# A change to a kernel

A Trainium2 kernel in raw Bass for eight cores. Each change is traced through the code before it is run; then its result is given, and at the end why.

## The inputs

From the reference program:

~~~python
D_MODEL = 2048
BATCH = 4
SEQ = 2048
DEPTH = 1
DEC_BATCH = 128
DEC_SEQ = 4
D_A = D_MODEL // 2
D_B = D_MODEL - D_A
DK = 128
H_A = D_A // DK
DV = D_A // H_A
CONV_W = 3
N_META = 16
CHUNK = 64
D_FF = -(-8 * D_MODEL // (3 * 256)) * 256
ALPHA = (2 * DEPTH) ** 0.25
BETA = (8 * DEPTH) ** -0.25
LN_EPS = 1e-5
RMS_EPS = 1e-6
N_IN = 2 * H_A * DK + 2 * H_A * DV + 3 * D_B
def setup_inputs(seed: int = 0) -> dict:
    key = jax.random.key(seed)
    ks = jax.random.split(key, 24)
    nrm = lambda i, shape: jax.random.normal(ks[i], shape, jnp.float32)
    col_scale = jnp.concatenate([
        jnp.ones((2 * H_A * DK,)),
        jnp.full((H_A * DV,), BETA),
        jnp.ones((H_A * DV + 2 * D_B,)),
        jnp.full((D_B,), BETA),
    ]).astype(jnp.float32)
    return {
        "x_prompt": nrm(0, (BATCH, SEQ, D_MODEL)),
        "x_sample": nrm(1, (DEC_BATCH, DEC_SEQ, D_MODEL)),
        "state_hgrn": 0.5 * nrm(2, (DEPTH, DEC_BATCH, H_A, DK, DV)),
        "state_conv": nrm(3, (DEPTH, DEC_BATCH, CONV_W - 1, D_B)),
        "meta_tokens": nrm(4, (N_META, D_MODEL)),
        "ln0_g": 1.0 + 0.02 * nrm(5, (D_MODEL,)),
        "ln0_b": 0.02 * nrm(6, (D_MODEL,)),
        "w_in": nrm(7, (DEPTH, D_MODEL, N_IN)) * D_MODEL ** -0.5 * col_scale,
        "b_f": 0.1 * nrm(8, (DEPTH, H_A * DK)),
        "lb_param": 0.1 * nrm(9, (DEPTH + 1, H_A * DK)),
        "gnorm_g": 1.0 + 0.02 * nrm(10, (DEPTH, H_A * DV)),
        "conv_w": nrm(11, (DEPTH, CONV_W, D_B)) * CONV_W ** -0.5,
        "w_o": nrm(12, (DEPTH, D_MODEL, D_MODEL)) * D_MODEL ** -0.5 * BETA,
        "ln1_g": 1.0 + 0.02 * nrm(13, (DEPTH, D_MODEL)),
        "ln1_b": 0.02 * nrm(14, (DEPTH, D_MODEL)),
        "w_gate": nrm(15, (DEPTH, D_MODEL, D_FF)) * D_MODEL ** -0.5,
        "w_up": nrm(16, (DEPTH, D_MODEL, D_FF)) * D_MODEL ** -0.5,
        "w_down": nrm(17, (DEPTH, D_FF, D_MODEL)) * D_FF ** -0.5 * BETA,
        "ln2_g": 1.0 + 0.02 * nrm(18, (DEPTH, D_MODEL)),
        "ln2_b": 0.02 * nrm(19, (DEPTH, D_MODEL)),
    }
~~~

## The kernel

This version passes the check below. Parts that the changes do not touch are left out, as marked.

~~~python
import os
import numpy as np
from contextlib import ExitStack
import concourse.bass as bass
import concourse.mybir as mybir
from concourse.bass_utils import run_bass_kernel_spmd
F32 = mybir.dt.float32
BF16 = mybir.dt.bfloat16
AF = mybir.ActivationFunctionType
ALU = mybir.AluOpType
D = 2048
KC = 16
NH = 8
# ... lines 14 to 18 left out
TO = 1090
OC = 2
SC = 1026
TP = 1040
NSLOT = 3
# ... lines 24 to 30 stand in the diff
C_ID = 0
C_MASK = 128
C_SMASK = 256
C_SEL = 320
C_FLAG = 336
C_ONES = 337
NCONST = 337 + 128
NLN = 18
NFG = 11
# ... lines 40 to 52 left out
class Sig:
    def __init__(self, sem, keys, step=1):
        self.sem = sem
        self.at = {k: step * (i + 1) for i, k in enumerate(keys)}
    def part(self, first, n):
# ... lines 58 to 63 stand in the diff
        units.append(("col", 256, "w_in", 1024 + 256 * u))
    for u in range(4):
        units.append(("col", 256, "w_in", 2048 + 256 * u))
    for H in range(2):
        for i in range(4):
            h = 4 * H + i
            units.append(("col", 128, "w_in", 1024 + 128 * h))
            units.append(("col", 128, "w_in", 128 * h))
        for u in range(2):
            units.append(("col", 256, "w_in", 2048 + 512 * H + 256 * u))
        for u in range(2):
            units.append(("col", 256, "w_in", 3072 + 512 * H + 256 * u))
        for j in range(4 * H, 4 * H + 4):
            units.append(("col", 128, "w_in", 5120 + 128 * j))
            units.append(("col", 128, "w_in", 6144 + 128 * j))
# ... lines 79 to 90 stand in the diff
U_H = [8, 32]
U_WO = 56
U_F = 64
U_GROWN = 66
GROWN_ORDER = [3, 4, 0, 1, 2]
def unit_slot(u):
    return u % NSLOT if u < U_GROWN else GROWN_ORDER[(u - U_GROWN) % 5]
def unit_uses():
    fills, last, out = {}, {}, []
# ... lines 100 to 103 left out
        last[s] = u
    return out
UNIT_USES = unit_uses()
def build_nc():
    nc = bass.Bass("TRN2", target_bir_lowering=False)
    def din(name, shape):
        return nc.dram_tensor(name, shape, F32, kind="ExternalInput").ap()
    def dout(name, shape):
        return nc.dram_tensor(name, shape, F32, kind="ExternalOutput").ap()
    xo = din("xo", [1024, D]); xs = din("xs", [66, D]); xp = din("xp", [TP, D])
    sh = din("sh", [16, NH, 128, 128]); scin_d = din("sc", [32, 1024])
# ... lines 115 to 125 left out
    with es:
        def sb(name, shape, dt=F32):
            return es.enter_context(nc.sbuf_tensor(name, shape, dt))
        arA = sb("arA", [128, KC * TO], BF16)
# ... lines 130 to 133 left out
        misc = sb("misc", [128, 5120], F32)
# ... lines 135 to 146 left out
        C2s = sb("C2s", [128, NH, 16], F32)
        mvs = sb("mvs", [128, 9, 2], F32)
        stt_ = [sb("stt%d" % i, [128, 4, 6], F32) for i in range(4)]
        mv_ = [sb("mv%d" % i, [128, 2], F32) for i in range(4)]
        sm_ = [sb("sm%d" % i, [128, 4], F32) for i in range(4)]
        ulast = sb("ulast", [128, 8, 2], F32)
        ps = es.enter_context(nc.psum_tensor("ps", [128, 8, 512], F32))
# ... lines 154 to 157 left out
        hT = xnT
# ... lines 159 to 169 left out
        g2 = arC[:, DOFF:DOFF + 4 * TO].rearrange("p (h t) -> p h t", h=4)
        EOFF = DOFF + 4360
        tt = [arC[:, EOFF + i * TO:EOFF + (i + 1) * TO] for i in range(4)]
        katok = tt[0][:, 0:512].bitcast(BF16).rearrange("p (h k) -> p h k", h=NH)
        tmpS = tt[3][:, 0:1024].rearrange("p (h v) -> p h v", h=NH)
        resid = [arC[:, 2048 * j:2048 * (j + 1)] for j in range(8)] + [rsamp[:]]
        Sin = [misc[:, 512 * i:512 * (i + 1)].rearrange("p (h v) -> p h v", h=4) for i in range(4)]
# ... lines 177 to 185 stand in the diff
        gsq = misc[:, 3584:4096]
        gon = misc[:, 4096:4608]
        scT = misc[:, 4608:4864].rearrange("p (j s) -> p j s", j=8)
        ulast_s = misc[:, 4864:5120].rearrange("p (j s) -> p j s", j=8)
        grs = rsamp[:, 0:512]
# ... lines 191 to 197 left out
        cout2 = misc[:2, 2560:3584]
# ... lines 199 to 201 left out
        sel = cst[:, C_SEL:C_SEL + 16]
        flag = cst[:, C_FLAG:C_FLAG + 1]
        ones = cst[:, C_ONES:C_ONES + 128]
        bfneg = cols[:, 0:8]; oml = cols[:, 8:16]; omlf = cols[:, 16:24]; gn = cols[:, 24:32]
        cw = cols[:, 32:56].rearrange("p (j i) -> p j i", i=3)
        noml = cols[:, 56:64]
        g0c = cols[:, 64:80]; b0c = cols[:, 80:96]; g1c = cols[:, 96:112]; b1c = cols[:, 112:128]
# ... lines 209 to 215 stand in the diff
            if kind == "col":
                return flat[:, 0:KC * width].rearrange("p (k c) -> p k c", k=KC)
            return flat.rearrange("p (k c) -> p k c", k=2)
        def sem(name):
            return es.enter_context(nc.semaphore(name))
        def sig(name, keys, step=1):
            return Sig(sem(name), list(keys), step)
        heads = range(NH)
        hh2 = [(h, f) for h in range(NH) for f in range(2)]
        gla9 = [(H, c) for H in range(2) for c in range(9)]
        gla8 = [(H, c) for H in range(2) for c in range(8)]
        samp = [(H, j) for H in range(2) for j in range(16)]
        bar = sem("bar")
        ld_cst = sem("ld_cst"); ld_vec = sem("ld_vec"); ld_sc = sem("ld_sc")
        vec_t = sem("vec_t"); vec_c = sem("vec_c"); lb_d = sem("lb_d"); lb_a = sem("lb_a"); omlf_d = sem("omlf_d")
# ... lines 231 to 237 stand in the diff
        pz_b = sig("pz_b", heads); pz_d = sig("pz_d", heads); pz_e = sig("pz_e", heads)
        pz_ka = sig("pz_ka", heads); pz_c = sig("pz_c", heads)
        pv_fm = sig("pv_fm", range(18)); pv_ev = sig("pv_ev", range(18))
        ps_t = sig("ps_t", range(9)); ps_ka = sig("ps_ka", range(9)); ps_kv = sig("ps_kv", range(9))
        ps_tm = sig("ps_tm", range(9)); ps_S = sig("ps_S", range(9))
        z_fm = sig("z_fm", heads); q_fm = sig("q_fm", heads)
        z_sg = sig("z_sg", hh2); z_ln = sig("z_ln", hh2); z_b = sig("z_b", hh2); z_d = sig("z_d", hh2)
        z_e = sig("z_e", hh2); z_ka = sig("z_ka", hh2); q_si = sig("q_si", hh2); q_e = sig("q_e", hh2)
        q_a = sig("q_a", hh2); q_eb = sig("q_eb", hh2); q_b = sig("q_b", hh2)
        v_fm = sig("v_fm", gla9); v_ev = sig("v_ev", gla9)
        g_fm = sig("g_fm", heads); g_si = sig("g_si", heads); g_mg = sig("g_mg", heads)
# ... lines 249 to 255 left out
        a_tm = sig("a_tm", gla8); a_S = sig("a_S", gla8); a_r = sig("a_r", gla9); a_lg = sig("a_lg", gla9)
        a_rs = sig("a_rs", gla9); a_on = sig("a_on", gla9); a_out = sig("a_out", gla9)
        a_si = sig("a_si", range(2)); a_ks = sig("a_ks", range(2))
        st_sp = sem("st_sp")
        ld_si = [sem("ld_si%d" % i) for i in range(4)]
        si_b = sig("si_b", samp); si_o = sig("si_o", samp)
        f_t1 = sem("f_t1"); f_c1 = sem("f_c1"); f_t2 = sem("f_t2"); f_c2 = sem("f_c2"); st_c = sem("st_c")
        ld_A = sem("ld_A"); ld_B = sem("ld_B"); ln_sc = sig("ln_sc", range(2))
        ld_r = [sem("ld_r%d" % i) for i in range(9)]
        r_n = sig("r_n", range(9)); r_g = sig("r_g", range(9)); r_b = sig("r_b", range(9))
# ... lines 266 to 279 stand in the diff
            unit_done[u] = (pz_fm, 2 * u + 1)
            unit_done[U_V + u] = (pv_fm, 9 * (u // 2) + 8)
        for H in range(2):
            for i in range(4):
                unit_done[U_H[H] + 2 * i] = (z_fm, 4 * H + i)
                unit_done[U_H[H] + 2 * i + 1] = (q_fm, 4 * H + i)
                unit_done[U_H[H] + 12 + 3 * i] = (c_fm, 4 * H + i)
                unit_done[U_H[H] + 13 + 3 * i] = (x_fm, 4 * H + i)
                unit_done[U_H[H] + 14 + 3 * i] = (b_fm, 4 * H + i)
            for i in range(2):
                unit_done[U_H[H] + 8 + i] = (v_fm, (H, 8))
# ... lines 291 to 301 stand in the diff
        def w_wait(e, u):
            e.wait_ge(w_ld[unit_slot(u)], 16 * (UNIT_USES[u][0] + 1))
        xsrc = [xp[c0:c0 + R, :] for c0, R in PRE_TILES] + [xo[128 * j:128 * (j + 1), :] for j in range(8)] + [xs[:, :]]
        rsrc = [xo[128 * j:128 * (j + 1), :] for j in range(8)] + [xs[0:64, :]]
        ydst = [y_own[128 * j:128 * (j + 1), :] for j in range(8)] + [y_samp[:, :]]
        def tensor_program(e):
            def fm(wv, cb, xT, groups, banks):
                ins = None
                for k in range(KC):
                    for gi, (c0, c1) in enumerate(groups):
# ... lines 312 to 327 left out
            def ln0_T(t):
                e.wait_ge(ln_xn.sem, ln_xn.at[t])
# ... lines 330 to 347 left out
            for h in range(NH):
                u = h // 2
                w_wait(e, u)
                if h > 0:
                    e.wait_ge(pz_sg.sem, pz_sg.at[h - 1])
                fm(unit_view(u), 128 * (h % 2), xnT_pre, PRE_GROUPS, [0, 1, 2]).then_inc(pz_fm.sem)
# ... lines 354 to 358 left out
            for half in range(2):
                for ti, (c0, R) in enumerate(PRE_TILES):
                    n = 9 * half + ti
                    if ti == 0:
                        w_wait(e, U_V + 2 * half)
                        w_wait(e, U_V + 2 * half + 1)
                    if n >= 3:
                        e.wait_ge(pv_ev.sem, pv_ev.at[n - 3])
                    v_tile([unit_view(U_V + 2 * half), unit_view(U_V + 2 * half + 1)], xnT_pre, c0, R, n % 3).then_inc(pv_fm.sem)
# ... lines 368 to 385 left out
            barrier(e, 1)
# ... lines 387 to 464 left out
            for H in range(2):
                b = U_H[H]
                for i in range(4):
                    h = 4 * H + i
                    w_wait(e, b + 2 * i)
# ... lines 470 to 474 left out
                    fm(unit_view(b + 2 * i), 0, xnT, OWN_GROUPS, [0, 1, 2]).then_inc(z_fm.sem)
                    w_wait(e, b + 2 * i + 1)
                    if i > 0:
                        e.wait_ge(q_si.sem, q_si.at[(h - 1, 1)])
                    fm(unit_view(b + 2 * i + 1), 0, xnT, OWN_GROUPS, [3, 4, 5]).then_inc(q_fm.sem)
                w_wait(e, b + 8)
                w_wait(e, b + 9)
                for ti, (c0, R) in enumerate(OWN_TILES):
                    if ti >= 2:
                        e.wait_ge(v_ev.sem, v_ev.at[(H, ti - 2)])
                    v_tile([unit_view(b + 8), unit_view(b + 9)], xnT, c0, R, 6 + ti % 2).then_inc(v_fm.sem)
                for i in range(4):
                    h = 4 * H + i
                    if i % 2 == 0:
                        w_wait(e, b + 10 + i // 2)
# ... lines 490 to 495 left out
                    fm(unit_view(b + 10 + i // 2), 128 * (i % 2), xnT, OWN_GROUPS, [0, 1, 2] if i % 2 == 0 else [3, 4, 5]).then_inc(g_fm.sem)
# ... lines 497 to 499 left out
                for jj in range(4):
                    j = 4 * H + jj
                    w_wait(e, b + 12 + 3 * jj)
                    if jj > 0:
                        e.wait_ge(b_y.sem, b_y.at[j - 1])
                    fm(unit_view(b + 12 + 3 * jj), 0, xnT, OWN_GROUPS, [0, 1, 2]).then_inc(c_fm.sem)
                    gla_piece(H, 3 * jj + 1)
                    w_wait(e, b + 13 + 3 * jj)
                    e.wait_ge(c_ev.sem, c_ev.at[j])
                    fm(unit_view(b + 13 + 3 * jj), 0, xnT, OWN_GROUPS, [0, 1, 2]).then_inc(x_fm.sem)
                    gla_piece(H, 3 * jj + 2)
                    w_wait(e, b + 14 + 3 * jj)
                    e.wait_ge(x_u.sem, x_u.at[j])
                    fm(unit_view(b + 14 + 3 * jj), 0, xnT, OWN_GROUPS, [0, 1, 2]).then_inc(b_fm.sem)
# ... lines 514 to 523 left out
            barrier(e, 2)
            for n in range(8):
                w_wait(e, U_WO + n)
# ... lines 527 to 536 left out
            for t, (c0, R) in enumerate(OWN_TILES):
                e.wait_ge(n_xn.sem, n_xn.at[t])
                if t >= 2:
                    e.wait_ge(n_ea.sem, n_ea.at[t - 2])
                    e.wait_ge(n_ed.sem, n_ed.at[t - 2])
                ln_transposes(resid[t], R, 4 * (t % 2)).then_inc(n_T.sem)
            barrier(e, 3)
            def samp_kv(j):
                e.wait_ge(u_km.sem, u_km.at[j])
                if j > 0:
                    e.wait_ge(u_S.sem, u_S.at[j - 1])
                for h in range(NH):
# ... lines 549 to 589 stand in the diff
            def rstd(sm, mv, R, mv_sig, lg_sig, rs_sig, t):
                e.wait_ge(mv_sig.sem, mv_sig.at[t])
                act(sm[:R, 2:3], mv[:R, 1:2], AF.Ln, bias=LN_EPS).then_inc(lg_sig.sem)
                e.wait_ge(lg_sig.sem, lg_sig.at[t])
                act(sm[:R, 0:1], sm[:R, 2:3], AF.Exp, scale=-0.5).then_inc(rs_sig.sem)
            def ln0_norm(t):
                q, R = t % 4, LN_ROWS[t]
                xt = xst[ln_slot(t)]
                rstd(sm_[q], mv_[q], R, ln_mv, ln_lg, ln_rs, t)
                e.wait_ge(ln_nb.sem, ln_nb.at[t])
                act(xt[:R], xt[:R], AF.Identity, scale=sm_[q][:R, 0:1], bias=sm_[q][:R, 1:2]).then_inc(ln_xn.sem)
            def ln_evac(dstT, pieces, b0, gc, bc):
                ins = None
                for kb in range(KC):
                    if (kb // 4) % 2 == 0:
                        for (r0, nr, c0) in pieces:
                            o = (kb % 4) * 128 + r0
                            ins = act(dstT[:, kb, c0:c0 + nr], ps[:, b0 + kb // 4, o:o + nr], AF.Identity,
                                      scale=gc[:, kb:kb + 1], bias=bc[:, kb:kb + 1])
# ... lines 609 to 624 left out
            act(scT.rearrange("p j s -> p (j s)"), ps[:, 0, 0:256], AF.Copy).then_inc(sct_a)
# ... lines 626 to 631 left out
            for h in range(NH):
# ... lines 633 to 643 left out
                act(tt[1][:, 16:TP], tt[0][:, 16:TP], AF.Ln, scale=nomlf[:, h:h + 1], bias=1.0).then_inc(pz_ln.sem)
                e.wait_ge(pz_d.sem, pz_d.at[h])
                act(tt[3][:, 0:TP], tt[1][:, 0:TP], AF.Exp, scale=-1.0).then_inc(pz_e.sem)
# ... lines 647 to 655 left out
            for half in range(2):
                for ti, (c0, R) in enumerate(PRE_TILES):
                    n = 9 * half + ti
                    e.wait_ge(pv_fm.sem, pv_fm.at[n])
                    act(v_pre[:R, ti, 512 * half:512 * half + 512], ps[:R, n % 3, 0:512], AF.Copy).then_inc(pv_ev.sem)
                    if half == 1:
# ... lines 662 to 666 left out
                        act(katok[:R].rearrange("p h k -> p (h k)"), psb[:R, 3, 0:1024], AF.Copy).then_inc(ps_ka.sem)
            barrier(e, 1)
            def split_evac(dst, banks, h, func, done, **kw):
                act(dst[:, 0:512], ps[:, banks[0], 0:512], func, **kw)
                act(dst[:, 512:514], ps[:, banks[1], 0:2], func, **kw).then_inc(done.sem)
                act(dst[:, 514:1024], ps[:, banks[1], 2:512], func, **kw)
                act(dst[:, 1024:1090], ps[:, banks[2], 0:66], func, **kw).then_inc(done.sem)
            def head(H, i):
# ... lines 675 to 679 left out
                for hf, (a0, a1) in enumerate(HALVES):
                    e.wait_ge(z_sg.sem, z_sg.at[(h, hf)])
                    act(tt[1][:, a0:a1], tt[0][:, a0:a1], AF.Ln, scale=noml[:, h:h + 1], bias=1.0).then_inc(z_ln.sem)
# ... lines 683 to 690 left out
                    act(tt[3][:, a0:a1], tt[1][:, a0:a1], AF.Exp, scale=-1.0).then_inc(z_e.sem)
# ... lines 692 to 694 left out
                for hf, (a0, a1) in enumerate(HALVES):
                    act(tt[3][:, a0:a1], tt[1][:, a0:a1], AF.Exp).then_inc(q_e.sem)
                    e.wait_ge(q_a.sem, q_a.at[(h, hf)])
                    act(tt[3][:, a0:a1], tt[2][:, a0:a1], AF.Exp).then_inc(q_eb.sem)
            def state_copy(H, c):
# ... lines 700 to 703 left out
                act(Sb[:, hs, :], Sf[:, hs, :], AF.Copy).then_inc(s_cp.sem)
            def piece_A(H, c):
# ... lines 706 to 709 left out
                act(gkatok[q][:R, :, :].rearrange("p h k -> p (h k)"), psb[:R, 3, 0:512], AF.Copy).then_inc(a_gk.sem)
# ... lines 711 to 716 left out
            def piece_C(H, c):
# ... lines 718 to 721 left out
                act(grs[:, 0:ncol], ps[:, 4, 0:ncol], AF.Ln, scale=1.0 / 128.0, bias=RMS_EPS).then_inc(a_lg.sem)
                e.wait_ge(a_lg.sem, a_lg.at[(H, c)])
                act(grs[:, 0:ncol], grs[:, 0:ncol], AF.Exp, scale=-0.5).then_inc(a_rs.sem)
            def samp_copy(H, j):
                sl, n = j % 4, 16 * H + j
                e.wait_ge(ld_si[sl], 16 * (n // 4 + 1))
                if n >= 4:
                    e.wait_ge(si_o.sem, n - 3)
                act(Sjb[sl], Sin[sl], AF.Copy).then_inc(si_b.sem)
# ... lines 731 to 756 left out
            for H in range(2):
                for i in range(4):
                    head(H, i)
                for ti, (c0, R) in enumerate(OWN_TILES):
                    e.wait_ge(v_fm.sem, v_fm.at[(H, ti)])
                    act(v_tok[:R, ti, 0:512], ps[:R, 6 + ti % 2, 0:512], AF.Copy).then_inc(v_ev.sem)
# ... lines 763 to 770 left out
                for jj in range(4):
# ... lines 772 to 782 left out
                    act(ulast_s[:, j, :].rearrange("p (s t) -> p s t", t=2),
                        tt[2][:, 0:96].rearrange("p (s t) -> p s t", t=6)[:, :, 4:6], AF.Copy).then_inc(x_ul.sem)
                    gla_piece(H, 3 * jj + 3)
            e.wait_ge(f_t1, 1)
            act(cout2, ps[:2, 0:2, :].rearrange("p b c -> p (b c)"), AF.Copy).then_inc(f_c1)
            e.wait_ge(f_t2, 1)
            act(cout, ps[:32, 2:4, :].rearrange("p b c -> p (b c)"), AF.Copy).then_inc(f_c2)
            barrier(e, 2)
            for t, (c0, R) in enumerate(OWN_TILES):
                e.wait_ge(ld_r[t], 16)
                act(resid[t][:R], resid[t][:R], AF.Identity, scale=mvs[:R, t, 0:1], bias=mvs[:R, t, 1:2]).then_inc(r_n.sem)
            for t in range(10):
                if t < 9:
# ... lines 796 to 798 left out
                    act(resid[t][:R], resid[t][:R], AF.Identity, scale=sm_[q][:R, 0:1], bias=sm_[q][:R, 1:2]).then_inc(n_xn.sem)
                if t > 0:
                    c0, R = OWN_TILES[t - 1]
                    e.wait_ge(n_T.sem, n_T.at[t - 1])
                    ln_evac(hT, [(0, R, c0)], 4 * ((t - 1) % 2), g1c, b1c).then_inc(n_ea.sem)
            barrier(e, 3)
            def silu_gate(m):
                n = H_GROUPS[m % 3][1] - H_GROUPS[m % 3][0]
                e.wait_ge(f_gu.sem, f_gu.at[m])
                if m >= 2:
                    e.wait_ge(f_ac.sem, f_ac.at[m - 2])
                act(sgt[m % 2][:, 0:n], ps[:, 0 if m % 2 == 0 else 2, 0:n], AF.Silu).then_inc(f_sg.sem)
            for m in range(12 * NFG):
                silu_gate(m)
# ... lines 813 to 820 stand in the diff
            def scalar(out, in0, s1, op0, s2=None, op1=None):
                if op1 is None:
                    return e.tensor_scalar(out=out, in0=in0, scalar1=s1, scalar2=None, op0=op0)
                return e.tensor_scalar(out=out, in0=in0, scalar1=s1, scalar2=s2, op0=op0, op1=op1)
            def fused(out, in0, s, in1, op0, op1):
                return e.scalar_tensor_tensor(out=out, in0=in0, scalar=s, in1=in1, op0=op0, op1=op1)
            def stats(src, R, q, t, bn_sig, mv_sig):
                for i in range(4):
                    ins = e.bn_stats(out=stt_[q][:R, i, :], in_=src[:R, i * 512:(i + 1) * 512])
                ins.then_inc(bn_sig.sem)
                e.wait_ge(bn_sig.sem, bn_sig.at[t])
                e.bn_aggr(out=mv_[q][:R, :], in_=stt_[q][:R].rearrange("p a b -> p (a b)")).then_inc(mv_sig.sem)
            def neg_mean(R, q, t, mv_sig, rs_sig, nb_sig):
                e.wait_ge(mv_sig.sem, mv_sig.at[t])
                e.wait_ge(rs_sig.sem, rs_sig.at[t])
                fused(sm_[q][:R, 1:2], mv_[q][:R, 0:1], -1.0, sm_[q][:R, 0:1], ALU.mult, ALU.mult).then_inc(nb_sig.sem)
            def ln0_stats(t):
# ... lines 838 to 841 left out
                if t >= 9:
                    e.wait_ge(ln_nb.sem, ln_nb.at[t])
# ... lines 844 to 883 left out
            for h in range(NH):
# ... lines 885 to 890 left out
                e.tensor_tensor_scan(out=tt[2][:, 0:TP], data0=mask_pre[:, :], data1=tt[1][:, 0:TP],
                                     initial=0.0, op0=ALU.mult, op1=ALU.add).then_inc(pz_b.sem)
# ... lines 893 to 896 left out
                tensor(d3, b3, b3[:, :, 64:65].broadcast_to([128, 8, 128]), ALU.subtract).then_inc(pz_d.sem)
# ... lines 898 to 904 left out
            for ti, (c0, R) in enumerate(PRE_TILES):
# ... lines 906 to 914 left out
                tensor(tmpS, pv, C1p[:, :, ti:ti + 1].broadcast_to([128, NH, 128]), ALU.mult).then_inc(ps_tm.sem)
                e.wait_ge(ps_tm.sem, ps_tm.at[ti])
                tensor(Sf[:], Sf[:], tmpS, ALU.add).then_inc(ps_S.sem)
            barrier(e, 1)
            def head(H, i):
                h = 4 * H + i
                for hf, (a0, a1) in enumerate(HALVES):
# ... lines 922 to 925 left out
                    e.tensor_tensor_scan(out=tt[2][:, a0:a1], data0=mask_own[:, a0:a1], data1=tt[1][:, a0:a1], initial=0.0,
                                         op0=ALU.mult, op1=ALU.add).then_inc(z_b.sem)
# ... lines 928 to 936 left out
                    tensor(do, bo, bo[:, :, 64:65].broadcast_to([128, 4, 128]), ALU.subtract).then_inc(z_d.sem)
                    e.wait_ge(z_e.sem, z_e.at[(h, hf)])
                    fused(ka[:, i, a0:a1], tt[0][:, a0:a1], oml[:, h:h + 1], tt[3][:, a0:a1], ALU.mult, ALU.mult).then_inc(z_ka.sem)
                for hf, (a0, a1) in enumerate(HALVES):
                    e.wait_ge(q_si.sem, q_si.at[(h, hf)])
                    e.wait_ge(q_e.sem, q_e.at[(h, hf)])
                    tensor(qa[:, i, a0:a1], tt[0][:, a0:a1], tt[3][:, a0:a1], ALU.mult).then_inc(q_a.sem)
                    e.wait_ge(q_eb.sem, q_eb.at[(h, hf)])
                    tensor(qb[:, i, a0:a1], tt[0][:, a0:a1], tt[3][:, a0:a1], ALU.mult).then_inc(q_b.sem)
            def piece_A(H, c):
# ... lines 947 to 950 left out
                if c < 8:
                    tensor(gATm[q][:, :, :], ps[:, 4, :].rearrange("p (h t) -> p h t", h=4),
                           maskT.rearrange("p (o t) -> p o t", o=1).broadcast_to([128, 4, 128]), ALU.mult).then_inc(a_m.sem)
                else:
                    e.wait_ge(a_o.sem, a_o.at[(H, 7)])
                    tensor(gATm[0][:64, :, 0:64], ps[:64, 4, 0:256].rearrange("p (h t) -> p h t", h=4),
                           smask[:64, :].rearrange("p (o t) -> p o t", o=1).broadcast_to([64, 4, 64]), ALU.mult).then_inc(a_m.sem)
            def piece_B(H, c):
# ... lines 959 to 962 left out
                tensor(Sf[:, hs, :], Sf[:, hs, :], C2o[:, hs, c:c + 1].broadcast_to([128, 4, 128]), ALU.mult).then_inc(a_sm.sem)
                e.wait_ge(a_kv.sem, a_kv.at[(H, c)])
                tensor(gtmp[:, :, :], ps[:, 7, :].rearrange("p (h v) -> p h v", h=4),
                       C1o[:, hs, c:c + 1].broadcast_to([128, 4, 128]), ALU.mult).then_inc(a_tm.sem)
                e.wait_ge(a_tm.sem, a_tm.at[(H, c)])
                tensor(Sf[:, hs, :], Sf[:, hs, :], gtmp[:, :, :], ALU.add).then_inc(a_S.sem)
# ... lines 969 to 999 left out
            for H in range(2):
# ... lines 1001 to 1008 left out
                for jj in range(4):
# ... lines 1010 to 1028 left out
                    fused(cv[:, 0:1024], U[:, 1:1025], cw[:, j, 1:2], cv[:, 0:1024], ALU.mult, ALU.add).then_inc(x_t2.sem)
# ... lines 1030 to 1033 left out
                    fused(cvs, Us[:, :, 1:5], cw[:, j, 1:2], cvs, ALU.mult, ALU.add).then_inc(x_s1.sem)
                    e.wait_ge(x_s1.sem, x_s1.at[j])
                    fused(cvs, Us[:, :, 0:4], cw[:, j, 0:1], cvs, ALU.mult, ALU.add).then_inc(x_cv.sem)
# ... lines 1037 to 1043 left out
            barrier(e, 2)
            def scale_ln(k):
                e.wait_ge(ld_A, 16 * (k + 1))
                scalar(lnA, lnA, ALPHA, ALU.mult)
                e.wait_ge(ld_B, 16 * (k + 1))
                scalar(lnB, lnB, ALPHA, ALU.mult).then_inc(ln_sc.sem)
            scale_ln(0)
            e.wait_ge(ln_sc.sem, ln_sc.at[0])
            for t, (c0, R) in enumerate(OWN_TILES):
                rt = resid[t]
                e.wait_ge(r_n.sem, r_n.at[t])
                tensor(rt[:R], rt[:R], lnA[:R], ALU.mult).then_inc(r_g.sem)
                e.wait_ge(r_g.sem, r_g.at[t])
                tensor(rt[:R], rt[:R], lnB[:R], ALU.add).then_inc(r_b.sem)
            scale_ln(1)
            e.wait_ge(r_b.sem, r_b.at[8])
            for m in range(72):
                n, t = m // 9, m % 9
                R = OWN_TILES[t][1]
                rs = resid[t][:R, 256 * n:256 * (n + 1)]
                e.wait_ge(wo_fm.sem, wo_fm.at[m])
                tensor(rs, rs, ps[:R, m % 4, 0:256], ALU.add).then_inc(wo_ad.sem)
            e.wait_ge(ln_sc.sem, ln_sc.at[1])
            for t in range(10):
                if t < 9:
                    q, R = t % 4, OWN_TILES[t][1]
                    e.wait_ge(wo_ad.sem, wo_ad.at[63 + t])
                    stats(resid[t], R, q, t, n_bn, n_mv)
                    neg_mean(R, q, t, n_mv, n_rs, n_nb)
                if t > 0:
                    c0, R = OWN_TILES[t - 1]
                    rt = resid[t - 1]
                    e.wait_ge(n_T.sem, n_T.at[t - 1])
                    ln_evac(hT, [(0, R, c0)], 4 * ((t - 1) % 2), g1c, b1c).then_inc(n_ed.sem)
# ... lines 1078 to 1123 stand in the diff
                    kind, width, name, o = UNITS[u]
                    fills, last = UNIT_USES[u]
                    if last is not None:
                        done, key = unit_done[last]
                        e.wait_ge(done.sem, done.at[key])
                    src = mats[name][:, o:o + width] if kind == "col" else mats[name][o:o + 256, :]
                    e.dma_start(out=unit_view(u), in_=src.rearrange("(k p) c -> p k c", p=128)).then_inc(w_ld[unit_slot(u)], 16)
# ... lines 1131 to 1140 left out
            for t, (c0, R) in enumerate(OWN_TILES):
                e.wait_ge(n_g.sem, n_g.at[t])
                if t == 0:
                    e.wait_ge(ln_sc.sem, ln_sc.at[1])
                e.tensor_tensor(out=resid[t][:R], in0=resid[t][:R], in1=lnB[:R], op=ALU.add).then_inc(n_b.sem)
# ... lines 1146 to 1152 stand in the diff
            for t in range(NLN):
                before = ln_prev_in_slot(t)
                if before:
                    e.wait_ge(ln_T.sem, ln_T.at[before[-1]])
                e.dma_start(out=xst[ln_slot(t)][:LN_ROWS[t]], in_=xsrc[t]).then_inc(ld_x[ln_slot(t)], 16)
            barrier(e, 1)
            for H in range(2):
                for j in range(16):
# ... lines 1161 to 1166 left out
                    e.dma_start(out=Sin[j % 4], in_=sh[j, 4 * H:4 * H + 4].rearrange("h k v -> k h v")).then_inc(ld_si[j % 4], 16)
# ... lines 1168 to 1173 left out
            barrier(e, 2)
            e.dma_start(out=lnA, in_=ln0_g.partition_broadcast(128)).then_inc(ld_A, 16)
            e.dma_start(out=lnB, in_=ln0_b.partition_broadcast(128)).then_inc(ld_B, 16)
            for t, (c0, R) in enumerate(OWN_TILES):
                e.dma_start(out=resid[t][:R], in_=rsrc[t]).then_inc(ld_r[t], 16)
            e.wait_ge(r_b.sem, r_b.at[8])
            e.dma_start(out=lnA, in_=ln1_g.partition_broadcast(128)).then_inc(ld_A, 16)
# ... lines 1181 to 1205 stand in the diff
                tensor_program(e)
            @block.scalar
            def _(e):
                scalar_program(e)
            @block.vector
# ... lines 1211 to 1231 left out
def kernel(x_prompt, x_sample, state_hgrn, state_conv, meta_tokens, ln0_g, ln0_b,
# ... lines 1233 to 1244 left out
    for c in range(8):
        seq, half = c // 2, c % 2
# ... lines 1247 to 1267 left out
    R = res.results
# ... lines 1269 to 1274 left out
    for c in range(8):
        seq, half = c // 2, c % 2
# ... lines 1277 to 1284 left out
~~~

## The check

Each version is built for the chip and then run in the instruction-level simulator with its race detector on. The run must end, and the outputs must be finite and agree with the reference within bounds. A version can fail by a data race, a semaphore race, a deadlock, NaN or inf, wrong values, a read of memory that it has not written, or a refusal by the build. The simulator fills memory that was never written with NaN and refuses most reads of bytes that still belong to an earlier tile. The race detector takes semaphore waits and drains, with what follows from them, as order. Queue order serves between TensorE's matmuls and transposes, except in the row-tile case below; on another engine it does not order a compute instruction's write after an earlier compute instruction's read, whatever the distance. It also counts as data races, when nothing orders them, two engines on one PSUM bank and 32-partition quadrant, reads included; two matmuls from different row tiles of one tiling mode into one bank and quadrant; and two Pool instructions in which different Q7 cores both read or both write the same 16 partitions, the cores being counted from each operand's start partition. A wait on an engine's compute instruction covers its earlier compute instructions. Most reads of SBUF or PSUM bytes last written under another tensor's name are refused, padding included.

## Change 1, to the kernel above

~~~diff
--- before.py
+++ after.py
@@ -24,7 +24,7 @@
 SLOTW = 4096
 OWN_GROUPS = [(0, 512), (512, 1024), (1024, 1090)]
 PRE_GROUPS = [(0, 512), (512, 1024), (1024, 1040)]
-H_GROUPS = [(2, 514), (514, 1026), (1026, 1090)]
+H_GROUPS = [(2, 365), (365, 728), (728, 1090)]
 OWN_TILES = [(OC + 128 * j, 128) for j in range(8)] + [(SC, 64)]
 PRE_TILES = [(0, 16)] + [(16 + 128 * j, 128) for j in range(8)]
 HALVES = [(0, 514), (514, TO)]
@@ -58,6 +58,24 @@
         p = Sig(self.sem, ())
         p.at = {i: self.at[first + i] for i in range(n)}
         return p
+def ffn_steps():
+    steps = [("gu", 0, 0), ("gu", 0, 1)]
+    for g in range(1, NFG):
+        steps.append(("gu", g, 0))
+        if g < NFG - 1:
+            steps.append(("dn", g - 1, 0))
+        steps.append(("gu", g, 1))
+    steps.append(("dn", NFG - 1, 0))
+    return steps
+FFN_STEPS = ffn_steps()
+LN2_PARTS = [[(0, 2048)]] * 8 + [[(0, 1024), (1024, 2048)]]
+N_DN = 36 * (NFG - 1)
+def dn_first(g):
+    return 36 * g if g < NFG - 1 else 36 * (NFG - 2)
+def dn_tile(x, last):
+    return (x % 4, x // 4) if last else (x // 9, x % 9)
+def dn_bank(m):
+    return 4 + m % 2 if m < 72 else 4 + m % 4
 def weight_units():
     units = []
     for u in range(4):
@@ -79,12 +97,14 @@
             units.append(("col", 128, "w_in", 4096 + 128 * j))
     for n in range(8):
         units.append(("col", 256, "w_o", 256 * n))
-    for g in range(NFG):
-        for u in range(2):
+    for kind, g, u in FFN_STEPS:
+        if kind == "gu":
             units.append(("col", 256, "w_gate", 512 * g + 256 * u))
             units.append(("col", 256, "w_up", 512 * g + 256 * u))
-        for u in range(2):
-            units.append(("row", 2048, "w_down", 512 * g + 256 * u))
+        else:
+            for gg in ([g] if g < NFG - 1 else [NFG - 2, NFG - 1]):
+                for v in range(2):
+                    units.append(("row", 2048, "w_down", 512 * gg + 256 * v))
     return units
 UNITS = weight_units()
 U_V = 4
@@ -177,9 +197,8 @@
         Sjb = [misc[:, 2048 + 256 * i:2048 + 256 * (i + 1)].bitcast(BF16).rearrange("p (h v) -> p h v", h=4) for i in range(4)]
         lnA = misc[:, 0:2048]; lnB = misc[:, 2048:4096]
         sgt = [misc[:, 4096:4608], misc[:, 4608:5120]]
-        actT = arA[:, 0:4 * TO].rearrange("p (k t) -> p k t", k=4)
-        XS3 = 4 * TO + 2 * SLOTW
-        Sin3 = [arA[:, XS3 + 2048 * i:XS3 + 2048 * (i + 1)].bitcast(F32).rearrange("p (h v) -> p h v", h=NH) for i in range(2)]
+        actT = [arA[:, 4 * TO * i:4 * TO * (i + 1)].rearrange("p (k t) -> p k t", k=4) for i in range(2)]
+        Sin3 = [misc[:, 1024 * i:1024 * (i + 1)].rearrange("p (h v) -> p h v", h=NH) for i in range(4)]
         km3 = Sf[:].rearrange("p h v -> p (h v)")[:, 0:512].bitcast(BF16).rearrange("p (h k) -> p h k", h=NH)
         ks_all = mask_pre[:, 0:1024].rearrange("p (h k) -> p h k", h=NH)
         vecs = misc[:, 3584:3712]
@@ -209,7 +228,7 @@
         bfr = cols[:, 128:136]
         nomlf = cols[:, 136:144]
         slot_mem = [slots[:, i, :] for i in range(NSLOT)] + \
-                   [arA[:, 4 * TO + i * SLOTW:4 * TO + (i + 1) * SLOTW] for i in range(2)]
+                   [arA[:, 8 * TO + i * SLOTW:8 * TO + (i + 1) * SLOTW] for i in range(2)]
         def unit_view(u):
             kind, width, _, _ = UNITS[u]
             flat = slot_mem[unit_slot(u)]
@@ -231,7 +250,7 @@
         cols_d = sem("cols_d"); masks = sem("masks"); sct_t = sem("sct_t"); sct_a = sem("sct_a"); sf0 = sem("sf0")
         ld_x = [sem("ld_x%d" % i) for i in range(4)]
         ln_bn = sig("ln_bn", range(NLN + 18)); ln_mv = sig("ln_mv", range(NLN + 18)); ln_lg = sig("ln_lg", range(NLN + 18))
-        ln_rs = sig("ln_rs", range(NLN + 18)); ln_nb = sig("ln_nb", range(NLN + 18)); ln_xn = sig("ln_xn", range(NLN + 18))
+        ln_rs = sig("ln_rs", range(NLN + 18)); ln_nb = sig("ln_nb", range(NLN + 18)); ln_xn = sig("ln_xn", range(NLN + 19))
         ln_T = sig("ln_T", range(NLN)); ln_ea = sig("ln_ea", range(NLN)); ln_ed = sig("ln_ed", range(NLN))
         w_ld = [sem("w_ld%d" % i) for i in range(5)]
         pz_fm = sig("pz_fm", heads); pz_sg = sig("pz_sg", heads); pz_ln = sig("pz_ln", heads)
@@ -266,14 +285,14 @@
         wo_fm = sig("wo_fm", range(72)); wo_ad = sig("wo_ad", range(72))
         n_bn = ln_bn.part(NLN, 9); n_mv = ln_mv.part(NLN, 9); n_lg = ln_lg.part(NLN, 9); n_rs = ln_rs.part(NLN, 9)
         n_nb = ln_nb.part(NLN, 9); n_xn = ln_xn.part(NLN, 9); n_T = sig("n_T", range(9)); n_ea = sig("n_ea", range(9))
-        n_ed = sig("n_ed", range(9)); n_gs = sig("n_gs", range(18)); n_bs = sig("n_bs", range(18)); n_g = n_gs.part(0, 9); n_b = n_bs.part(0, 9)
-        gu = range(12 * NFG); dn = range(36 * NFG)
+        n_ed = sig("n_ed", range(9)); n_gs = sig("n_gs", range(19)); n_bs = sig("n_bs", range(17)); y_bl = sig("y_bl", range(2)); y_ag = sig("y_ag", range(9)); n_g = n_gs.part(0, 9); n_b = n_bs.part(0, 9)
+        gu = range(12 * NFG); dn = range(N_DN)
         f_gu = sig("f_gu", gu); f_sg = sig("f_sg", gu); f_ac = sig("f_ac", gu)
         f_dn = sig("f_dn", dn); f_ad = sig("f_ad", dn)
-        ld_s3 = [sem("ld_s3%d" % i) for i in range(2)]; st_s3 = [sem("st_s3%d" % i) for i in range(2)]
+        ld_s3 = [sem("ld_s3%d" % i) for i in range(4)]; st_s3 = [sem("st_s3%d" % i) for i in range(4)]; st_y2 = [sem("st_y2%d" % i) for i in range(2)]
         u_km = sig("u_km", range(16)); u_kv = sig("u_kv", range(16)); u_de = sig("u_de", range(16)); u_S = sig("u_S", range(16))
         y_bn = ln_bn.part(NLN + 9, 9); y_mv = ln_mv.part(NLN + 9, 9); y_lg = ln_lg.part(NLN + 9, 9); y_rs = ln_rs.part(NLN + 9, 9)
-        y_nb = ln_nb.part(NLN + 9, 9); y_xn = ln_xn.part(NLN + 9, 9); y_g = n_gs.part(9, 9); y_b = n_bs.part(9, 9)
+        y_nb = ln_nb.part(NLN + 9, 9); y_xn = ln_xn.part(NLN + 9, 10); y_g = n_gs.part(9, 10); y_b = n_bs.part(9, 8)
         st_y = sem("st_y")
         unit_done = {}
         for u in range(4):
@@ -291,11 +310,17 @@
                 unit_done[U_H[H] + 10 + i] = (g_fm, 4 * H + 2 * i + 1)
         for n in range(8):
             unit_done[U_WO + n] = (wo_fm, 9 * n + 8)
-        for g in range(NFG):
-            for u in range(4):
-                unit_done[U_F + 6 * g + u] = (f_gu, 12 * g + 6 * (u // 2) + 5)
-            for u in range(2):
-                unit_done[U_F + 6 * g + 4 + u] = (f_dn, 36 * g + 35)
+        ffn_unit = {}
+        u = U_F
+        for kind, g, half in FFN_STEPS:
+            ffn_unit[(kind, g, half)] = u
+            if kind == "gu":
+                n, done = 2, (f_gu, 12 * g + 6 * half + 5)
+            else:
+                n, done = (2 if g < NFG - 1 else 4), (f_dn, dn_first(g) + 35)
+            for i in range(n):
+                unit_done[u + i] = done
+            u += n
         def barrier(e, k):
             e.drain().then_inc(bar, 1)
             e.wait_ge(bar, 4 * k)
@@ -549,41 +574,54 @@
                     ins = e.matmul(ps[:, 6 + h // 4, (h % 4) * 128:(h % 4 + 1) * 128], lhsT=km3[:64, h, :],
                                    rhs=vs_all[:64, h * 128:(h + 1) * 128], start=True, stop=True)
                 ins.then_inc(u_kv.sem)
-            for g in range(NFG):
-                for u in range(2):
-                    ug = U_F + 6 * g + 2 * u
-                    w_wait(e, ug)
-                    w_wait(e, ug + 1)
-                    gw, uw = unit_view(ug), unit_view(ug + 1)
-                    for bb in range(2):
-                        for gi, (c0, c1) in enumerate(H_GROUPS):
-                            m = 12 * g + 6 * u + 3 * bb + gi
-                            gb, ub = (0, 1) if m % 2 == 0 else (2, 3)
-                            if m >= 2:
-                                e.wait_ge(f_ac.sem, f_ac.at[m - 2])
-                            for k in range(KC):
-                                e.matmul(ps[:, gb, 0:c1 - c0], lhsT=gw[:, k, 128 * bb:128 * (bb + 1)], rhs=hT[:, k, c0:c1],
-                                         start=(k == 0), stop=(k == KC - 1))
-                            for k in range(KC):
-                                ins = e.matmul(ps[:, ub, 0:c1 - c0], lhsT=uw[:, k, 128 * bb:128 * (bb + 1)], rhs=hT[:, k, c0:c1],
-                                               start=(k == 0), stop=(k == KC - 1))
-                            ins.then_inc(f_gu.sem)
-                            if m % 2 == 0 and m < 32:
-                                samp_kv(m // 2)
-                ud = U_F + 6 * g + 4
-                w_wait(e, ud)
-                w_wait(e, ud + 1)
+            def gate_up(g, u):
+                ug = ffn_unit[("gu", g, u)]
+                w_wait(e, ug)
+                w_wait(e, ug + 1)
+                gw, uw = unit_view(ug), unit_view(ug + 1)
+                for bb in range(2):
+                    for gi, (c0, c1) in enumerate(H_GROUPS):
+                        m = 12 * g + 6 * u + 3 * bb + gi
+                        gb = 2 * (m % 2)
+                        if m >= 2:
+                            e.wait_ge(f_ac.sem, f_ac.at[m - 2])
+                        for k in range(KC):
+                            e.matmul(ps[:, gb, 0:c1 - c0], lhsT=gw[:, k, 128 * bb:128 * (bb + 1)], rhs=hT[:, k, c0:c1],
+                                     start=(k == 0), stop=(k == KC - 1))
+                        for k in range(KC):
+                            ins = e.matmul(ps[:, gb + 1, 0:c1 - c0], lhsT=uw[:, k, 128 * bb:128 * (bb + 1)], rhs=hT[:, k, c0:c1],
+                                           start=(k == 0), stop=(k == KC - 1))
+                        ins.then_inc(f_gu.sem)
+                        if m % 2 == 0 and m < 32:
+                            samp_kv(m // 2)
+            def down(g):
+                last = g == NFG - 1
+                ud = ffn_unit[("dn", g, 0)]
+                chunks = [(g - 1, kc) for kc in range(4)] if last else []
+                chunks += [(g, kc) for kc in range(4)]
+                for i in range(len(chunks) // 2):
+                    w_wait(e, ud + i)
                 e.wait_ge(f_ac.sem, f_ac.at[12 * g + 11])
                 for x in range(36):
-                    m = 36 * g + x
-                    n, t = (x // 9, x % 9) if g < NFG - 1 else (x % 4, x // 4)
+                    m = dn_first(g) + x
+                    n, t = dn_tile(x, last)
                     c0, R = OWN_TILES[t]
-                    if m >= 2:
+                    if m == 74:
+                        e.wait_ge(u_S.sem, u_S.at[15])
+                    if m >= 4:
+                        e.wait_ge(f_ad.sem, f_ad.at[m - 2 if m < 74 else m - 4])
+                    elif m >= 2:
                         e.wait_ge(f_ad.sem, f_ad.at[m - 2])
-                    for kc in range(4):
-                        ins = e.matmul(ps[:R, 4 + m % 2, :], lhsT=actT[:, kc, c0:c0 + R],
-                                       rhs=unit_view(ud + kc // 2)[:, kc % 2, 512 * n:512 * (n + 1)], start=(kc == 0), stop=(kc == 3))
+                    for i, (gg, kc) in enumerate(chunks):
+                        ins = e.matmul(ps[:R, dn_bank(m), :], lhsT=actT[gg % 2][:, kc, c0:c0 + R],
+                                       rhs=unit_view(ud + i // 2)[:, i % 2, 512 * n:512 * (n + 1)],
+                                       start=(i == 0), stop=(i == len(chunks) - 1))
                     ins.then_inc(f_dn.sem)
+            for kind, g, u in FFN_STEPS:
+                if kind == "gu":
+                    gate_up(g, u)
+                else:
+                    down(g)
         def scalar_program(e):
             def act(out, in_, func, scale=1.0, bias=0.0):
                 return e.activation(out=out, in_=in_, func=func, bias=bias, scale=scale)
@@ -813,8 +851,12 @@
             for t in range(9):
                 q, R = t % 4, OWN_TILES[t][1]
                 rstd(sm_[q], mv_[q], R, y_mv, y_lg, y_rs, t)
+                e.wait_ge(y_rs.sem, y_rs.at[t])
+                act(sm_[q][:R, 1:2], sm_[q][:R, 3:4], AF.Copy, scale=sm_[q][:R, 0:1]).then_inc(y_nb.sem)
                 e.wait_ge(y_nb.sem, y_nb.at[t])
-                act(resid[t][:R], resid[t][:R], AF.Identity, scale=sm_[q][:R, 0:1], bias=sm_[q][:R, 1:2]).then_inc(y_xn.sem)
+                for a0, a1 in LN2_PARTS[t]:
+                    act(resid[t][:R, a0:a1], resid[t][:R, a0:a1], AF.Identity,
+                        scale=sm_[q][:R, 0:1], bias=sm_[q][:R, 1:2]).then_inc(y_xn.sem)
         def vector_program(e):
             def tensor(out, in0, in1, op):
                 return e.tensor_tensor(out=out, in0=in0, in1=in1, op=op)
@@ -1078,46 +1120,75 @@
                     tensor(rt[:R], rt[:R], lnA[:R], ALU.mult).then_inc(n_g.sem)
             barrier(e, 3)
             def samp_state(j):
-                sl = j % 2
+                sl = j % 4
+                if j > 0:
+                    e.wait_ge(u_kv.sem, u_kv.at[j - 1])
+                scalar(km3[:64], ks_all[:64, :, :], sel[:64, j:j + 1], ALU.mult).then_inc(u_km.sem)
+                e.wait_ge(ld_s3[sl], 16 * (j // 4 + 1))
+                tensor(Sin3[sl], Sin3[sl], C2s[:, :, j:j + 1].broadcast_to([128, NH, 128]), ALU.mult).then_inc(u_de.sem)
                 e.wait_ge(u_kv.sem, u_kv.at[j])
                 e.wait_ge(u_de.sem, u_de.at[j])
                 tensor(Sin3[sl], Sin3[sl], ps[:, 6:8, :].rearrange("p b (h v) -> p (b h) v", v=128), ALU.add).then_inc(u_S.sem)
-            for g in range(NFG):
-                for x in range(12):
+            def gate_up(g, u):
+                for x in range(6 * u, 6 * u + 6):
                     m = 12 * g + x
                     c0, c1 = H_GROUPS[m % 3]
-                    ub = 1 if m % 2 == 0 else 3
                     e.wait_ge(f_sg.sem, f_sg.at[m])
-                    if x == 0 and g > 0:
-                        e.wait_ge(f_dn.sem, f_dn.at[36 * g - 1])
-                    tensor(actT[:, x // 3, c0:c1], sgt[m % 2][:, 0:c1 - c0], ps[:, ub, 0:c1 - c0], ALU.mult).then_inc(f_ac.sem)
+                    if x == 0 and g >= 2:
+                        e.wait_ge(f_dn.sem, f_dn.at[dn_first(g - 2) + 35])
+                    tensor(actT[g % 2][:, x // 3, c0:c1], sgt[m % 2][:, 0:c1 - c0], ps[:, 2 * (m % 2) + 1, 0:c1 - c0],
+                           ALU.mult).then_inc(f_ac.sem)
                     if m % 2 == 0 and m < 32:
-                        j = m // 2
-                        sl = j % 2
-                        if j > 0:
-                            e.wait_ge(u_kv.sem, u_kv.at[j - 1])
-                        scalar(km3[:64], ks_all[:64, :, :], sel[:64, j:j + 1], ALU.mult).then_inc(u_km.sem)
-                        e.wait_ge(ld_s3[sl], 16 * (j // 2 + 1))
-                        tensor(Sin3[sl], Sin3[sl], C2s[:, :, j:j + 1].broadcast_to([128, NH, 128]), ALU.mult).then_inc(u_de.sem)
-                        samp_state(j)
+                        samp_state(m // 2)
+            def add_down(m, n, t):
+                R = OWN_TILES[t][1]
+                rs = resid[t][:R, 512 * n:512 * (n + 1)]
+                e.wait_ge(f_dn.sem, f_dn.at[m])
+                tensor(rs, rs, ps[:R, dn_bank(m), :], ALU.add).then_inc(f_ad.sem)
+            def ln2_stats(m, n, t):
+                R = OWN_TILES[t][1]
+                e.wait_ge(f_ad.sem, f_ad.at[m])
+                return e.bn_stats(out=stt_[t % 4][:R, n, :], in_=resid[t][:R, n * 512:(n + 1) * 512])
+            def ln2_gain(t):
+                R = OWN_TILES[t][1]
+                for i, (a0, a1) in enumerate(LN2_PARTS[t]):
+                    e.wait_ge(y_xn.sem, y_xn.at[t + i])
+                    tensor(resid[t][:R, a0:a1], resid[t][:R, a0:a1], lnA[:R, a0:a1], ALU.mult).then_inc(y_g.sem)
+            def down(g):
+                if g > 0:
+                    e.wait_ge(f_ad.sem, f_ad.at[dn_first(g) - 1])
                 for x in range(36):
-                    m = 36 * g + x
-                    n, t = (x // 9, x % 9) if g < NFG - 1 else (x % 4, x // 4)
-                    R = OWN_TILES[t][1]
-                    rs = resid[t][:R, 512 * n:512 * (n + 1)]
-                    e.wait_ge(f_dn.sem, f_dn.at[m])
-                    if g > 0:
-                        e.wait_ge(f_ad.sem, f_ad.at[36 * g - 1])
-                    tensor(rs, rs, ps[:R, 4 + m % 2, :], ALU.add).then_inc(f_ad.sem)
-                    if g == NFG - 1 and n == 3:
-                        rt, q = resid[t], t % 4
-                        e.wait_ge(f_ad.sem, f_ad.at[m])
-                        stats(rt, R, q, t, y_bn, y_mv)
-                        neg_mean(R, q, t, y_mv, y_rs, y_nb)
-                        if t == 0:
-                            e.wait_ge(ld_A, 48)
-                        e.wait_ge(y_xn.sem, y_xn.at[t])
-                        tensor(rt[:R], rt[:R], lnA[:R], ALU.mult).then_inc(y_g.sem)
+                    n, t = dn_tile(x, False)
+                    add_down(dn_first(g) + x, n, t)
+            def down_last():
+                first = dn_first(NFG - 1)
+                e.wait_ge(f_ad.sem, f_ad.at[first - 1])
+                e.wait_ge(ld_A, 48)
+                for t in range(9):
+                    q, R, m = t % 4, OWN_TILES[t][1], first + 4 * t
+                    add_down(m, 0, t)
+                    for n in range(1, 4):
+                        add_down(m + n, n, t)
+                        ln2_stats(m + n - 1, n - 1, t)
+                    ln2_stats(m + 3, 3, t).then_inc(y_bn.sem)
+                    if t > 0:
+                        ln2_gain(t - 1)
+                    e.wait_ge(y_bn.sem, y_bn.at[t])
+                    e.bn_aggr(out=mv_[q][:R, :], in_=stt_[q][:R].rearrange("p a b -> p (a b)")).then_inc(y_ag.sem)
+                    e.wait_ge(y_ag.sem, y_ag.at[t])
+                    scalar(sm_[q][:R, 3:4], mv_[q][:R, 0:1], -1.0, ALU.mult).then_inc(y_mv.sem)
+                ln2_gain(8)
+                e.wait_ge(ld_B, 48)
+                for i, (a0, a1) in enumerate(LN2_PARTS[8]):
+                    e.wait_ge(y_g.sem, y_g.at[8 + i])
+                    tensor(resid[8][:64, a0:a1], resid[8][:64, a0:a1], lnB[:64, a0:a1], ALU.add).then_inc(y_bl.sem)
+            for kind, g, u in FFN_STEPS:
+                if kind == "gu":
+                    gate_up(g, u)
+                elif g < NFG - 1:
+                    down(g)
+                else:
+                    down_last()
         def gpsimd_program(e):
             def load_units(a, b):
                 for u in range(a, b):
@@ -1146,7 +1217,7 @@
             e.wait_ge(bar, 12)
             load_units(U_GROWN, len(UNITS))
             e.wait_ge(ld_B, 48)
-            for t, (c0, R) in enumerate(OWN_TILES):
+            for t, (c0, R) in enumerate(OWN_TILES[:8]):
                 e.wait_ge(y_g.sem, y_g.at[t])
                 e.tensor_tensor(out=resid[t][:R], in0=resid[t][:R], in1=lnB[:R], op=ALU.add).then_inc(y_b.sem)
         def sync_program(e):
@@ -1181,25 +1252,28 @@
             e.dma_start(out=lnB, in_=ln1_b.partition_broadcast(128)).then_inc(ld_B, 16)
             e.wait_ge(n_g.sem, n_g.at[8])
             e.wait_ge(n_b.sem, n_b.at[8])
+            barrier(e, 3)
+            for j in range(18):
+                if j < 16:
+                    if j >= 4:
+                        e.wait_ge(st_s3[j % 4], 16 * (j // 4))
+                    e.dma_start(out=Sin3[j % 4], in_=sh[j].rearrange("h k v -> k h v")).then_inc(ld_s3[j % 4], 16)
+                if j >= 2:
+                    e.wait_ge(u_S.sem, u_S.at[j - 2])
+                    e.dma_start(out=s_s[j - 2].rearrange("h k v -> k h v"), in_=Sin3[(j - 2) % 4]).then_inc(st_s3[(j - 2) % 4], 16)
+            for i in range(4):
+                e.wait_ge(st_s3[i], 64)
             e.dma_start(out=lnA, in_=ln2_g.partition_broadcast(128)).then_inc(ld_A, 16)
             e.dma_start(out=lnB, in_=ln2_b.partition_broadcast(128)).then_inc(ld_B, 16)
-            barrier(e, 3)
-            for j in range(16):
-                sl = j % 2
-                if j >= 2:
-                    e.wait_ge(st_s3[sl], 16 * (j // 2))
-                e.dma_start(out=Sin3[sl], in_=sh[j].rearrange("h k v -> k h v")).then_inc(ld_s3[sl], 16)
-                if j >= 1:
-                    e.wait_ge(u_S.sem, u_S.at[j - 1])
-                    e.dma_start(out=s_s[j - 1].rearrange("h k v -> k h v"), in_=Sin3[1 - sl]).then_inc(st_s3[1 - sl], 16)
-            e.wait_ge(u_S.sem, u_S.at[15])
-            e.dma_start(out=s_s[15].rearrange("h k v -> k h v"), in_=Sin3[1]).then_inc(st_s3[1], 16)
-            for t, (c0, R) in enumerate(OWN_TILES):
+            for t in range(8):
                 e.wait_ge(y_b.sem, y_b.at[t])
-                e.dma_start(out=ydst[t], in_=resid[t][:R]).then_inc(st_y, 16)
-            e.wait_ge(st_s3[0], 128)
-            e.wait_ge(st_s3[1], 128)
-            e.wait_ge(st_y, 144)
+                e.dma_start(out=ydst[t], in_=resid[t]).then_inc(st_y, 16)
+            for i, (a0, a1) in enumerate(LN2_PARTS[8]):
+                e.wait_ge(y_bl.sem, y_bl.at[i])
+                e.dma_start(out=y_samp[:, a0:a1], in_=resid[8][:64, a0:a1]).then_inc(st_y2[i], 16)
+            e.wait_ge(st_y, 128)
+            e.wait_ge(st_y2[0], 16)
+            e.wait_ge(st_y2[1], 16)
         with nc.Block() as block:
             @block.tensor
             def _(e):
~~~

### Trace

1. The diff, in order.
- `H_GROUPS` becomes (2,365),(365,728),(728,1090).
- `ffn_steps`, `LN2_PARTS`, `N_DN`, `dn_first`, `dn_tile` and `dn_bank` are new. Weight units follow `FFN_STEPS`.
- `actT` becomes two buffers in `arA`, `Sin3` becomes four slots in `misc[:, 0:4096]`, and slots 3 and 4 move to `8 * TO`.
- `ln_xn` gets 37 keys, `n_gs` 19 and `n_bs` 17. `y_bl`, `y_ag`, `st_y2` are new; `ld_s3` and `st_s3` have four each. `unit_done` is rebuilt through `ffn_unit`.
- Tensor: `gate_up` and `down`, with down banks 4..7. Scalar: `-mean*rstd` and split parts. Vector: a new order and `down_last`. Pool: eight tiles only. Sync: Sin3 traffic, late ln2 loads, split final store.

2. Groups. Widths are 363, 363 and 362, each at most 512, so one bank and one `sgt` half hold them. Their union 2..1090 is what `OWN_TILES` (2..1026, 1026..1090) reads. m%3 equals gi because 12g+6u+3bb is divisible by 3. Closed.

3. Space. `arA` has 16*1090 = 17440 elements. `actT` ends at 8720, the two slots at 8720+8192 = 16912. Fits. Sin3[3] ends at 4096, where `sgt[0]` begins.

4. Units. Steps: gu00, gu01, gu10, dn0, gu11, gu20, dn1, gu21, ..., gu9,0, dn8, gu9,1, gu10,0, gu10,1, dn10. The last takes four units (gg = 9 and 10). Total 44+18+4 = 66, the same count from `weight_units` and `ffn_unit`. Units 64 and 65 are gu00 in slots 1 and 2; 66, 67 go to 3, 4; 68 to slot 0, 69 to slot 1 after unit 64, and so on with period 5. Can the last down, holding four slots, block? Its fourth unit reuses the slot of unit ud-2, the gate unit of gu10,1, released by `f_gu` 131, which precedes `down(10)`. No cycle. Every unit is waited for by `w_wait` (`range(len(chunks) // 2)` gives 2 or 4).

5. Chunk indexing. x//3 = 2u+bb is the actT row. Down reads `unit_view(ud + i // 2)[:, i % 2, ...]` with `actT[gg % 2][:, kc, ...]`: i=0..3 is g=9 in buffer 1, i=4..7 is g=10 in buffer 0. Rows 512*gg+256*v+128*k match. `start` is at i=0 only, `stop` at i=7, one bank each. Correct values.

6. actT reuse. Writer g=2 waits `f_dn.at[dn_first(0) + 35]` = key 35, from dn0. Writer g=10 waits key 323, from dn8, which the tensor queue issues before gu9,1. Buffer 1 at g=1 has no FFN reader earlier, and barrier 3 lies before it. Down waits `f_ac.at[12 * g + 11]`; at dn0 that is key 11, produced before gu10. Closed in both directions.

7. Down banks. m<72 uses banks 4,5 and waits f_ad[m-2]. m=72 is bank 4, last read by m=70, waited; 73 is bank 5 after 71. m=74 is the first in bank 6: could it meet the vector read of `ps[:, 6:8]`? samp_kv(15) comes at m=30 in gu21, before dn2, whose first m is 72; `e.wait_ge(u_S.sem, u_S.at[15])` closes the read, and m=75 (bank 7) follows it. m=76 returns to bank 4 after f_ad[72]. m=359 takes bank 7 after f_ad[355]. The gate banks 0..3 keep the f_ac[m-2] wait, which follows the Silu read through f_sg.

8. Engine order. Tensor and Vector run the same step list, and Scalar runs all 132 Silus before LN2. At m=0 the tensor queue increments f_gu, then waits u_km[0]; Vector does f_sg, f_ac, km3, u_km, then waits for ld_s3 and u_kv. No wait runs backward. The same pattern at m=16 lies before dn0 on both engines.

9. Sin3. Each slot is loaded four times. At j=4, Sync waits st_s3[0] >= 16, and store 0 was issued at j=2 after u_S[0]; it loads, then stores 2. At j=17 it stores 15. Vector waits 16*(j//4+1): 16 for j=3, 32 for j=4, 64 for j=15. The next load of a slot follows the prior u_S, so no wait can be met by a different DMA. Do the first loads hit lnA/lnB still in use by ln1? Vector's `n_g` and Pool's `n_b` are waited on before `barrier(e, 3)`. Do the ln2 loads hit live Sin3? All four `st_s3` reach 64 first. Full DMA counts are used, which the Trainium skill's DMA page says is what proves landing. `ld_A` and `ld_B` reach 48 on the third load.

10. resid in ordinary downs. `down(g)` waits f_ad[dn_first(g)-1] before the first add; chunks within one down are disjoint. dn0 follows barrier 3, which follows n_b[8].

11. `down_last`, t=0: f_ad keys 324..327. Each bn_stats waits for its own chunk's add. The last increments y_bn, then aggregate, y_ag, then column 3 gets -mean and y_mv. Scalar waits y_mv, so it starts after every add and statistic of the tile. It makes rstd in column 0, waits y_rs, and `act(..., AF.Copy, scale=sm_[q][:R, 0:1])` gives -mean*rstd in column 1. The Identity then gives (x-mean)*rstd. Is a pointer scale legal with Copy? The Trainium skill's ScalarE page gives scale as an immediate or a per-partition pointer and lists no exclusion, though the tables page mentions special operand handling for Copy; the bias is the immediate 0.0, as in the other Copies.

12. Reuse at t=4 of q=0. stt_[0] was last read by aggregate t=0, waited through y_ag[0]. mv_[0] is rewritten after `ln2_gain(3)`, which waits y_xn[3]; that covers Scalar's reads of mv_[0] and sm_[0] at t=0, and Vector's read of mv_[0], which y_mv[0] carried to Scalar. Scalar rewrites sm columns 0..2 after y_mv[4], which comes after that same wait, so its own write-after-read is ordered by a semaphore chain. At t=8, `ln2_gain(7)` does the same. Column 3 was unused before.

13. Tail counts. y_xn: eight tiles plus two parts = 10 keys. `ln2_gain(8)` uses keys 8 and 9; y_g has 10. Pool handles t=0..7 with 8 y_b keys. Vector adds lnB to tile 8 after ld_B and its own y_g. st_y is 8*16 = 128 and each st_y2 is 16. Both y_samp halves are stored.

14. Shared semaphore: `ln_nb` was raised by Vector in the n phase and is now raised by Scalar. Barrier 3 drains Vector after its 27th increment and Scalar starts at 28, so no wait can be met by a mix. The added semaphores number eight: two ld_s3, two st_s3, two st_y2, y_bl and y_ag. With lines 249-255 left out the total cannot be formed.

15. Weighing. No fault was found in slots, banks, counts or values. The riskiest new access is the down matmul into banks 6 and 7 from m=74, closed by the u_S[15] wait; next is ln2 into Sin3's bytes, closed by st_s3 at 64. What remains open is the pointer scale on Copy and the unseen semaphore budget. The forecast is a pass.

Verdict before the run: it passes the check (chance of passing: 86 in 100).

### Result

The version passed the check. It also gave the right result on a Trainium2 chip.

## Why change 1 passed

A near version deadlocked:

~~~text
DeadlockException: Deadlock detected!
simulate(): machine quiescent with 5 timeline(s) still parked — deadlock:
  Core 0: PE waits for PL, PL waits for PE.
  Core 0: PE is stuck at I-12180 (EventSemaphore, just after kernel.py:594): w_ld1 (Sem128) is 528 and must be >= 544. PL I-18429 (DMACopy, kernel.py:1203) would add 16, but comes 3 instructions after I-18426, where PL is stuck; 1 more instruction would add to it.
  Core 0: PL is stuck at I-18426 (EventSemaphore, just before kernel.py:1203): f_dn (Sem234) is 288 and must be >= 324. PE I-12187 (Matmult, kernel.py:618) would add 1, but comes 7 instructions after I-12180, where PE is stuck; 107 more instructions would add to it.
[cut]
~~~

From that version to this one:

~~~diff
--- before.py
+++ after.py
@@ -65,6 +65,4 @@
         if g < NFG - 1:
             steps.append(("dn", g - 1, 0))
-        else:
-            steps.append(("dn", NFG - 3, 0))
         steps.append(("gu", g, 1))
     steps.append(("dn", NFG - 1, 0))
~~~

The place that could most easily have broken is the fixed order of `FFN_STEPS`, which the tensor queue executes and Pool's `load_units` fills. The line that keeps it right is `if g < NFG - 1:` with no `else`: at g=10 no down stands between gu10,0 and gu10,1, so `down(8)` appears once, before gu9,1.

The near version's `else` appends `("dn", NFG - 3, 0)`, a second `down(8)`. By the printed `ffn_unit` loop, the later visit overwrites `ffn_unit[("dn", 8, 0)]`, so both trips look for the second pair of units. The first trip then waits on a fill further down Pool's queue, behind a refill that waits for that same trip.

The message fits. PE stops at `w_ld1` 528, needing 544. Pool stops earlier in its own queue on `f_dn` 288, needing 324. 324 is `dn_first(8) + 35` = 323 counted from one, the end of `down(8)`; 288 is the end of `down(7)`. So PE is at the start of the first `down(8)`, waiting for a unit that Pool fills only after that same down completes.

With one `down(8)`, its two units are filled after releases that precede it on the tensor queue.

The trace in hindsight. The forecast was right. Step 4 decided it: it listed the steps with dn8 once, counted 66 units and checked the release of the last down's fourth unit. Steps 6 and 8 add that `f_dn` key 323 comes before gu9,1 and that the engines share one order.
Step 14's count of eight added semaphores holds when recounted: old `ld_s3` and `st_s3` had two each, and the additions are two, two, two `st_y2`, `y_bl` and `y_ag`. 
The result settles the doubts left open in step 15: the pointer scale on Copy and the semaphore budget. Step 14 could form no total, because some of the semaphores stand in left-out lines.

To carry over. When a change drives the weight loads and the matmuls of a raw Bass kernel from one step list keyed by step, check that no key occurs twice, and that each unit's refill waits only on work that precedes its use on the tensor queue.
